# A change to a kernel

A Trainium2 kernel in raw Bass. Each change is traced through the code before it is run; then its result is given, and at the end why.

## The inputs

From the reference program:

~~~python
D_MODEL = 1024
BATCH = 1
SEQ = 512
DEPTH = 2
DEC_BATCH = 8
DEC_SEQ = 4
PAST_LEN = 4096
PAGE_SIZE = 128
D_FF = 2816
ML_HEADS = 4
ML_DK = 128
ML_DV = D_MODEL // ML_HEADS
GLA_HEADS = 4
GLA_DK = 128
GLA_DV = D_MODEL // GLA_HEADS
GLA_RANK = 16
GLA_TAU = 16.0
LRU_WIDTH = D_MODEL
LRU_BLOCKS = 8
LRU_BW = LRU_WIDTH // LRU_BLOCKS
LRU_C = 8.0
CONV_W = 4
CHUNK = 64
N_BRANCH = 3
EPS = 1e-6
ML_QK = ML_HEADS * ML_DK
GLA_QK = GLA_HEADS * GLA_DK
SPLITS = (ML_QK, ML_QK, D_MODEL, D_MODEL, 2 * ML_HEADS, GLA_QK, GLA_QK, D_MODEL, D_MODEL, GLA_RANK, LRU_WIDTH, LRU_WIDTH, N_BRANCH * D_MODEL)
D_IN = ML_QK * 2 + D_MODEL * 2 + 2 * ML_HEADS + GLA_QK * 2 + D_MODEL * 2 + GLA_RANK + LRU_WIDTH * 2 + N_BRANCH * D_MODEL
kernel_name = 'hybrid_mlstm_gla_rglru_macaron_step'
F32 = jnp.float32
~~~

The reference program's inputs, by name, type and shape:

~~~text
x_prompt: float32 [1, 512, 1024]
x_sample: float32 [8, 4, 1024]
state_mlstm_C: float32 [2, 8, 4, 256, 128]
state_mlstm_n: float32 [2, 8, 4, 128]
state_mlstm_m: float32 [2, 8, 4]
state_gla_S: float32 [2, 8, 4, 128, 256]
state_lru_h: float32 [2, 8, 1024]
state_lru_conv: float32 [2, 8, 3, 1024]
norm_ffn1: float32 [2, 1024]
w_ffn1_in: float32 [2, 1024, 5632]
w_ffn1_out: float32 [2, 2816, 1024]
norm_mix: float32 [2, 1024]
w_in: float32 [2, 1024, 11288]
b_ml_if: float32 [2, 8]
g_ml_norm: float32 [2, 1024]
w_gla_lr2: float32 [2, 16, 512]
b_gla_gate: float32 [2, 512]
g_gla_norm: float32 [2, 1024]
w_conv: float32 [2, 4, 1024]
b_conv: float32 [2, 1024]
w_lru_a: float32 [2, 8, 128, 128]
b_lru_a: float32 [2, 1024]
w_lru_i: float32 [2, 8, 128, 128]
b_lru_i: float32 [2, 1024]
lru_lambda: float32 [2, 1024]
w_out: float32 [2, 1024, 1024]
norm_ffn2: float32 [2, 1024]
w_ffn2_in: float32 [2, 1024, 5632]
w_ffn2_out: float32 [2, 2816, 1024]
norm_final: float32 [1024]
~~~

## The kernel

This version passes the check below. Parts that the changes do not touch are left out, as marked.

~~~python
from contextlib import ExitStack
import concourse.bass as bass
from concourse import mybir
F32 = mybir.dt.float32
F32R = mybir.dt.float32r
I32 = mybir.dt.int32
ALU = mybir.AluOpType
ACT = mybir.ActivationFunctionType
ds = bass.ds
P = 128
D = 1024
KT = D // P
DEPTH = 2
T = 512
SEQS, TS = 8, 4
# ... lines 16 to 19 left out
HEADS = 4
DK = 128
DV = D // HEADS
# ... lines 23 to 26 left out
LEVELS = [64, 32, 16, 8, 4, 2, 1]
NL = len(LEVELS)
NLS = 2
FF_HALVES = [12, 10]
# ... lines 31 to 33 left out
FFN_TILES = 2 * sum(FF_HALVES) + 2 * KT
# ... lines 35 to 37 left out
GATE_TILES = 2
MIX_TILES = GATE_TILES + 2 * HEADS * HEAD_TILES + KT // 2 * LRU_TILES
OUT_BLOCKS, OUT_TILES = KT // 2, KT
# ... lines 41 to 44 left out
TILE_MIX = FFN_TILES
TILE_OUT = TILE_MIX + MIX_TILES
TILE_FFN2 = TILE_OUT + OUT_TILES
LAYER_TILES = TILE_FFN2 + FFN_TILES
V_MIX, V_FFN2, V_NEXT, V_GML, V_GGLA = 0, 8, 16, 24, 32
V_CONV, V_BCONV, V_BA, V_BI, V_LAM, V_BGLA = 40, 72, 80, 88, 96, 104
V_COLS = 108
V_FIRST = DEPTH * V_COLS
V_ALL = V_FIRST + KT
GATE_W = KT * P
# ... lines 55 to 61 left out
        self.eng, self.sem, self.ready, self.n = eng, sem, ready, 0
# ... lines 63 to 72 left out
    def link(self, ins):
        self.n += 1
        ins.then_inc(self.sem, 1)
        self.eng.wait_ge(self.sem, self.n)
CONST_LOADS = 9
def trunk(nc, x_T, w_up1, w_down1, w_mix, w_gates, w_o, w_up2, w_down2, vec, b_if, w_lr2, w_ra, w_ri, consts, level_masks,
          m0, c0, n0, s0, h0, conv0, o_y, o_pc, o_pm, o_ps, o_ph, o_pconv,
          o_sc, o_sn, o_sm, o_ss, o_sh, o_sconv, rows_dram):
    with ExitStack() as ctx:
        def sb(name, shape, dt=F32, where=ctx):
            return where.enter_context(nc.sbuf_tensor(name, shape, dt))
        def sem(name):
            return ctx.enter_context(nc.semaphore(name))
        x = sb("x", [P, KT, N])
        xh = sb("xh", [P, KT, N], F32R)
        xl = sb("xl", [P, KT, N], F32R)
# ... lines 89 to 92 left out
        V = sb("vectors", [P, V_ALL])
# ... lines 94 to 100 left out
        xg = sb("xg", [P, N])
# ... lines 102 to 107 left out
        masks = sb("masks", [P, NL, P], I32)
# ... lines 109 to 114 left out
        t8 = sb("t8", [P, SEQS])
# ... lines 116 to 119 left out
        gwh, gwl = (t[:, FF_HALVES[1]:FF_HALVES[0], :].rearrange("p t n -> p (t n)")[:, 0:GATE_W] for t in (hh, hl))
# ... lines 121 to 127 left out
        qT = sb("qT", [P, N], where=heads)
# ... lines 129 to 131 left out
        seven = sb("seven", [P, NL, N], where=heads)
# ... lines 133 to 151 left out
        lxs = sb("lxs", [P, 2, SEQS, TS + 3], where=lru)
        xc = sb("xc", [P, 2, N], where=lru)
        ii = sb("ii", [P, 2, N], where=lru)
        tt = sb("tt", [P, 2, N], where=lru)
# ... lines 156 to 160 left out
        cv0 = sb("cv0", [P, KT, SEQS, 3], where=lru)
# ... lines 162 to 165 left out
        lru.close()
        def psum(name, shape):
            return ctx.enter_context(nc.psum_tensor(name, shape, F32))
# ... lines 169 to 175 stand in the diff
        tile_done = sem("tile_done")
        tile_free = sem("tile_free")
# ... lines 178 to 183 stand in the diff
        c8_ready = sem("c8_ready")
        c8_in = sem("c8_in")
        gate_loaded = sem("gate_loaded")
# ... lines 187 to 210 left out
        l_vec, l_w = sem("l_vectors_loaded"), sem("l_weights_loaded")
# ... lines 212 to 214 left out
        m_ready = sem("m_ready")
# ... lines 216 to 219 left out
        glr = xg[64:80, :]
        kh, bc, eb = sq, acc, sd
        rr, aa = sd, (sq, xg)
        def halves(ap):
            return ap.rearrange("p (a b) -> p a b", a=2)
        def banks(p):
            return p[:, :, 0:HALF]
        block = ctx.enter_context(nc.Block())
        @block.sync
        def _(sp):
            sp.dma_start(V[:], vec).then_inc(vec_loaded, 16)
# ... lines 231 to 234 left out
            def ffn(L, first, w_up, w_down, gates=False):
                n = L * LAYER_BLOCKS + first
                up = down = 0
                for half, tiles in enumerate(FF_HALVES):
                    if gates and half == 1:
                        sp.dma_start(gstage[:], w_gates[L]).then_inc(gate_loaded, 16)
                    with sp.Fori(0, tiles // 2) as i:
                        for j in range(2):
                            load(i * 2 + (n + j), j, w_up[L, i * 2 + (up + j)])
                    n = n + tiles
                    up += tiles
                    with sp.Fori(0, KT // 2) as i:
                        for j in range(2):
                            load(i * 2 + (n + j), j, w_down[L, i * 2 + (down + j), :, 0:tiles * P])
                    n = n + KT
                    down += KT
            sp.wait_ge(init_done, 1)
            with sp.Fori(0, DEPTH) as L:
                ffn(L, 0, w_up1, w_down1, gates=True)
# ... lines 254 to 259 left out
                ffn(L, BLK_FFN2, w_up2, w_down2)
# ... lines 261 to 266 left out
        def _(pool):
# ... lines 268 to 273 left out
            def split(half_n, through, slot, width):
# ... lines 275 to 279 left out
                pool.tensor_tensor(wl[:, slot, 0:width], stage[:, slot, 0:width],
                                   wh[:, slot, 0:width].bitcast(F32), ALU.subtract).then_inc(split_done, 1)
            def run(L, first, blocks, width, first_tile, tiles_each, ahead, before=None):
                half = L * (LAYER_BLOCKS // 2) + first // 2
                t = L * LAYER_TILES + first_tile
                last = t if before is None else L * LAYER_TILES + before
# ... lines 286 to 292 left out
            def gate_weights(L, free):
                pool.wait_ge(gate_loaded, L * 16 + 16)
                pool.wait_ge(tile_done, L * LAYER_TILES + (free + 2))
                chain.restart()
                chain.link(pool.tensor_tensor(gwh, gstage[:], spread(zero_t[:], 1, GATE_W), ALU.add))
                pool.tensor_tensor(gwl, gstage[:], gwh.bitcast(F32), ALU.subtract).then_inc(gate_split, 1)
            def ffn(L, first, first_tile, ahead, gates=False):
                for half, tiles in enumerate(FF_HALVES):
                    run(L, first, tiles, 2 * D, first_tile, 2, ahead)
                    if gates and half == 1:
                        gate_weights(L, first_tile)
                    run(L, first + tiles, KT, tiles * P, first_tile + 2 * tiles, 1, 2)
                    ahead = 1
                    first += tiles + KT
                    first_tile += 2 * tiles + KT
            pool.wait_ge(init_done, 1)
            with pool.Fori(0, DEPTH) as L:
                ffn(L, 0, 0, 1, gates=True)
                run(L, BLK_MIX, MIX_BLOCKS, 2 * D, TILE_MIX + GATE_TILES, 2, 1, before=FFN_TILES)
                run(L, BLK_OUT, OUT_BLOCKS, 2 * D, TILE_OUT, 2, 2)
                ffn(L, BLK_FFN2, TILE_FFN2, 2)
            chain.end()
        @block.tensor
        def _(pe):
            def three_pass(out, lhs, rhs, first, last):
                (lh, ll), (rh, rl) = lhs, rhs
                for a, b, f, z in ((lh, rh, first, False), (ll, rh, False, False), (lh, rl, False, last)):
# ... lines 320 to 322 left out
                pe.wait_ge(split_done, n + 3)
            def tile(t, slot, k_tiles, width, col, act=(xh, xl), weights=(wh, wl), late=None, fresh=None,
                     count=1):
# ... lines 326 to 333 stand in the diff
                    mm = three_pass(lambda h: p[:, h, 0:HALF],
                                    [lambda h, w=w: w[:, c0_:c0_ + P] for w in weights],
                                    [lambda h, a=a: a[:, k, h * HALF:(h + 1) * HALF] for a in act],
                                    k == 0, k == k_tiles - 1)
                mm.then_inc(tile_done, count)
# ... lines 339 to 343 left out
            def ffn_in_block(L, n, t, j, norm=None):
                block_ready(n)
                tile(t, 0, KT, 2 * P, 0, weights=(wh[:, j], wl[:, j]), fresh=norm)
                if norm is not None:
                    pe.wait_ge(acc_ready, norm)
                    norm_squares().then_inc(norm_sum, 1)
                tile(t + 1, 1, KT, 2 * P, P, weights=(wh[:, j], wl[:, j]))
            def ffn(L, first, first_tile, h_base, norm):
                n = L * LAYER_BLOCKS + first
                t = L * LAYER_TILES + first_tile
                hd = L * (2 * sum(FF_HALVES)) + h_base
                for half, tiles in enumerate(FF_HALVES):
                    start = 0
                    if half == 0:
                        for j in range(2):
                            ffn_in_block(L, n + j, t + 2 * j, j, norm if j == 0 else None)
                        start = 1
                    with pe.Fori(start, tiles // 2) as i:
                        for j in range(2):
                            ffn_in_block(L, i * 2 + (n + j), i * 4 + (t + 2 * j), j)
                    n, t, hd = n + tiles, t + 2 * tiles, hd + tiles
# ... lines 365 to 373 stand in the diff
                    pe.wait_ge(tile_free, t + which + 1)
                    for c, tok in enumerate(starts):
                        out = pair[which][:, c // 2, c % 2 * DV:(c % 2 + 1) * DV]
                        for k in range(KT):
                            for a, b, f, z in ((xh, wh, k == 0, False), (xl, wh, False, False),
                                               (xh, wl, False, k == KT - 1)):
# ... lines 380 to 382 left out
            def pair_block(n, t, j, after_first=None):
                block_ready(n)
                tile(t, 0, KT, 2 * P, 0, weights=(wh[:, j], wl[:, j]))
                if after_first:
                    after_first()
# ... lines 388 to 394 stand in the diff
                for c in range(NC + 1):
                    tok = c * C if c < NC else N - C
# ... lines 397 to 413 left out
            def mlstm_head(L, i):
                B = L * HEADS + i
                n = L * LAYER_BLOCKS + i * HEAD_BLOCKS + BLK_MIX
                t = L * LAYER_TILES + i * HEAD_TILES + (TILE_MIX + GATE_TILES)
                taken = L * (8 * HEADS) + i * 4 + 1
# ... lines 419 to 425 stand in the diff
                for c in range(NC):
                    sl = slice(c * C, (c + 1) * C)
                    pe.matmul(Q[:, 0, sl], kT[:, sl], qT[:, sl], start=True, stop=True)
                for c in range(NC):
                    sl = slice(c * C, (c + 1) * C)
                    pe.transpose(Q[:, 1, sl], kT[:, sl], ident[:])
                sm = slice(T, N)
                pe.matmul(Q[0:NS, 2, 0:NS], kT[:, sm], qT[:, sm], start=True, stop=True)
# ... lines 434 to 444 left out
                def over_chunks(v):
                    vs = slice(v * P, (v + 1) * P)
                    for c in range(NC):
                        sl = slice(c * C, (c + 1) * C)
# ... lines 449 to 476 left out
            def gla_head(L, i):
                B = L * HEADS + i
                n = L * LAYER_BLOCKS + i * HEAD_BLOCKS + (BLK_MIX + HEADS * HEAD_BLOCKS)
                t = L * LAYER_TILES + i * HEAD_TILES + (TILE_MIX + GATE_TILES + HEADS * HEAD_TILES)
                pe.wait_ge(b_lr, B * 16 + 16)
                pe.wait_ge(root_done, L * (2 * HEADS) + HEADS + 1 + i)
                for h in range(2):
                    mm = pe.matmul(Q[:, h, 0:HALF], lr2[64:80, :], xg[64:80, h * HALF:(h + 1) * HALF],
# ... lines 485 to 489 left out
                sm = slice(T, N)
# ... lines 491 to 494 left out
                def scores():
                    pe.wait_ge(b_fac, B + 1)
                    for r in range(NL + 1):
                        q = ring(r)
                        for c in range(NC):
                            sl = slice(c * C, (c + 1) * C)
                            lhs, rhs = (kT[:, sl], qT[:, sl]) if r == 0 else (seven[:, r - 1, sl], seven[:, r - 1, sl])
                            mm = pe.matmul(Q[:, q, sl], lhs, rhs, start=True, stop=True)
                        mm.then_inc(b_ring, 1)
                    q = ring(NL + 1)
                    for c in range(NC):
                        sl = slice(c * C, (c + 1) * C)
                        mm = pe.transpose(Q[:, q, sl], kh[:, sl], ident[:])
                    mm.then_inc(b_ring, 1)
                    q = ring(NL + 2)
                    pe.transpose(Q[0:NS, q, P:2 * P], kh[:, sm], ident[:])
                    pe.matmul(Q[0:NS, q, 0:NS], kT[:, sm], qT[:, sm], start=True, stop=True)
                    for e in range(NLS):
                        lv = seven[:, NL - NLS + e, sm]
# ... lines 514 to 519 left out
                def outputs():
# ... lines 521 to 526 left out
                    for v in range(2):
                        vs = slice(v * P, (v + 1) * P)
                        for c in range(NC):
                            sl = slice(c * C, (c + 1) * C)
# ... lines 531 to 544 left out
            def lru_pair(L, i, j2):
                pr = L * (KT // 2) + i * 2 + j2
                n = L * LAYER_BLOCKS + i * 6 + (BLK_MIX + 2 * HEADS * HEAD_BLOCKS + 3 * j2)
                t = L * LAYER_TILES + i * 12 + (TILE_MIX + GATE_TILES + 2 * HEADS * HEAD_TILES + 6 * j2)
# ... lines 549 to 563 left out
            with pe.Fori(0, DEPTH) as L:
                ffn(L, 0, 0, 0, L * (3 * KT) + KT)
# ... lines 566 to 572 left out
                    lru_pair(L, i, 1)
                with pe.Fori(0, OUT_BLOCKS // 2) as i:
                    for j in range(2):
# ... lines 576 to 585 stand in the diff
        @block.scalar
# ... lines 587 to 593 stand in the diff
                act.dma_start(dst[:], consts[0:dst.shape[0], col:col + width]).then_inc(const_loaded, 16)
                col += width
            act.dma_start(masks[:], level_masks).then_inc(const_loaded, 16)
            act.dma_start(bif[:], b_if).then_inc(const_loaded, 16)
            act.dma_start(m0t[:], m0).then_inc(const_loaded, 16)
            def ln_1p_exp_neg_abs(dst, src, done):
# ... lines 600 to 607 stand in the diff
            act.wait_ge(const_loaded, 16 * CONST_LOADS)
            for l in range(DEPTH):
                ln_1p_exp_neg_abs(c8[:, l * KT:(l + 1) * KT],
                                  V[:, l * V_COLS + V_LAM:l * V_COLS + V_LAM + KT], c8_in)
            def norm_root(k, tokens_too=False):
                act.wait_ge(norm_sum, k + 1)
                if tokens_too:
                    act.activation(sdT[:], Q[:, 2, 0:NC + 1], ACT.Sqrt, bias=eps_t[:], scale=1.0 / D)
                act.activation(halves(sd[:]), banks(Q[:, 0:2]), ACT.Sqrt, bias=eps_t[:],
# ... lines 617 to 626 stand in the diff
                    with act.Fori(0, tiles // 2) as i:
                        for j in range(2):
                            tile_taken(i * 4 + (t + 2 * j))
                            act.activation(sg[:], gs[:], ACT.Silu).then_inc(silu_done, 1)
                    t = t + 2 * tiles
# ... lines 632 to 638 stand in the diff
                    tile_taken(t + v)
                    act.activation(Gm[:, v, :], tg[:], ACT.Sigmoid).then_inc(gate_act, 1)
                for v in range(2):
# ... lines 642 to 644 left out
            def head_root():
                act.activation(halves(hsq[:, 1, :]), banks(Q[:, 0:2]), ACT.Sqrt, bias=eps_t[:],
                               scale=1.0 / DV).then_inc(root_done, 1)
            def mlstm_head(L, i):
                B = L * HEADS + i
                t = L * LAYER_TILES + i * HEAD_TILES + (TILE_MIX + GATE_TILES)
                stored = L * (16 * STORES) + i * 48 + 32
                act.dma_start(RB.rearrange("p a b -> p (a b)"),
                              spread(rows_dram[ds(i, 1), :], 0, P)).then_inc(a_rows, 16)
# ... lines 654 to 660 left out
                for c in range(NC):
                    sl = slice(c * C, (c + 1) * C)
# ... lines 663 to 677 left out
            def gla_head(L, i, last=False):
                B = L * HEADS + i
                t = L * LAYER_TILES + i * HEAD_TILES + (TILE_MIX + GATE_TILES + HEADS * HEAD_TILES)
# ... lines 681 to 690 left out
                act.activation(seven[:, 0:NL - NLS, 0:T], seven[:, 0:NL - NLS, 0:T], ACT.Exp, scale=inv)
                act.activation(seven[:, NL - NLS:NL, :], seven[:, NL - NLS:NL, :], ACT.Exp, scale=inv)
                act.activation(eb[:], bc[:], ACT.Exp, scale=inv)
                act.activation(kh[:], kh[:], ACT.Exp, scale=inv).then_inc(b_exp, 1)
# ... lines 695 to 706 left out
            def lru_pair(L, i, j2):
                pr = L * (KT // 2) + i * 2 + j2
                t = L * LAYER_TILES + i * 12 + (TILE_MIX + GATE_TILES + 2 * HEADS * HEAD_TILES + 6 * j2)
                def gates(j):
                    k = pr * 2 + j
                    g = L * V_COLS + i * 4 + (2 * j2 + j)
                    act.wait_ge(l_ri, k + 1)
                    act.activation(halves(rr[:]), banks(Q[:, 0:2]), ACT.Sigmoid, bias=V[:, ds(g + V_BA, 1)])
                    act.activation(halves(ii[:, j]), banks(Q[:, 2:4]), ACT.Sigmoid,
                                   bias=V[:, ds(g + V_BI, 1)]).then_inc(l_sig, 1)
                    act.wait_ge(l_sig, k + 2)
                    c = L * KT + i * 4 + (2 * j2 + j)
                    act.activation(aa[j][:], rr[:], ACT.Exp, scale=c8[:, ds(c, 1)])
                    act.activation(tt[:, j], rr[:], ACT.Tanh, scale=nc8[:, ds(c, 1)]).then_inc(l_at, 1)
                    act.wait_ge(l_min, k + 1)
                    act.activation(tt[:, j], tt[:, j], ACT.Sqrt).then_inc(l_mult, 1)
# ... lines 723 to 727 left out
                gates(1)
                gelu(1)
                for v in range(2):
# ... lines 731 to 737 stand in the diff
                ln_1p_exp_neg_abs(merged[0:HEADS, 6, :], merged[0:HEADS, 5, :], gate_ln)
                act.wait_ge(rows_ready, L + 1)
                act.dma_start(rows_dram, merged[0:HEADS, 0:4, :].rearrange("h a b -> h (a b)")).then_inc(rows_stored, 16)
# ... lines 741 to 751 left out
                act.dma_start(h0t[:], h0[L]).then_inc(l_vec, 16)
                act.dma_start(cv0[:], conv0[L]).then_inc(l_vec, 16)
# ... lines 754 to 757 left out
                    lru_pair(L, i, 1)
                act.wait_ge(lru_done, L * (KT // 2) + KT // 2 + 1)
                for dst, src in ((o_ph[L], ph), (o_sh[L], sh), (o_pconv[L], pcv), (o_sconv[L], scv)):
# ... lines 761 to 768 stand in the diff
        def _(dve):
            chain = Chain(dve, dve_chain, init_done)
            link = chain.link
            tt_, ts_, stt = dve.tensor_tensor, dve.tensor_scalar, dve.scalar_tensor_tensor
            rs2 = halves(rstd[:])
            def tile_ready(t):
                dve.wait_ge(tile_done, t + 3)
            def take(t, slot, dst, scale=None):
                tile_ready(t)
                if scale is None:
                    ins = tt_(halves(dst), banks(pair[slot]), rs2, ALU.mult)
                else:
                    ins = stt(halves(dst), banks(pair[slot]), scale, rs2, ALU.mult, ALU.mult)
# ... lines 782 to 790 stand in the diff
            def residual(t, slot, m, scale):
                tile_ready(t)
                stt(halves(x[:, m, :]), banks(pair[slot]), scale, halves(x[:, m, :]),
                    ALU.mult, ALU.add).then_inc(tile_free, 1)
                dve.wait_ge(tile_free, t + 3)
# ... lines 796 to 802 left out
            def ffn(L, first_tile, h_base, norm, g_col):
                t = L * LAYER_TILES + first_tile
                hd = L * (2 * sum(FF_HALVES)) + h_base
                reciprocal_norm(norm)
                for half, tiles in enumerate(FF_HALVES):
                    with dve.Fori(0, tiles // 2) as i:
                        chain.restart()
                        for j in range(2):
                            tj = i * 4 + (t + 2 * j)
                            take(tj, 0, gs[:])
                            take(tj + 1, 1, us[:])
                            dve.wait_ge(silu_done, hd + i * 2 + (j + 1))
                            link(tt_(hp[:], sg[:], us[:], ALU.mult))
                            hi = hh[:, i * 2 + j, :]
                            link(dve.tensor_copy(hi, hp[:]))
                            tt_(hl[:, i * 2 + j, :], hp[:], hi.bitcast(F32), ALU.subtract).then_inc(h_done, 1)
                            dve.wait_ge(h_done, hd + i * 2 + (j + 1))
                    t, hd = t + 2 * tiles, hd + tiles
                    if half == 1:
                        clear_acc()
                    with dve.Fori(0, KT // 2) as i:
                        chain.restart()
                        for j in range(2):
                            residual(i * 2 + (t + j), j, i * 2 + j, 0.5)
                            if half == 1:
                                prepare(i * 2 + j, g_col + i * 2 + j, norm * KT + i * 2 + (KT + j))
                    t = t + KT
            dve.memset(t8[:], 0.0).then_inc(tile_free, 2)
            dve.wait_ge(tile_free, 2)
            dve.memset(t8[:], 0.0).then_inc(root_done, 1)
            dve.wait_ge(root_done, 1)
            dve.memset(t8[:], 0.0).then_inc(head_samples, 1)
            dve.wait_ge(head_samples, 1)
            dve.memset(t8[:], 0.0).then_inc(l_sig, 1)
            dve.wait_ge(l_sig, 1)
            dve.memset(t8[:], 0.0).then_inc(lru_done, 1)
# ... lines 839 to 845 stand in the diff
            for l in range(DEPTH):
                s_ = slice(l * KT, (l + 1) * KT)
                lam = V[:, l * V_COLS + V_LAM:l * V_COLS + V_LAM + KT]
                link(ts_(t8[:, 0:KT], lam, -1.0, 0.0, ALU.mult, ALU.max))
                link(tt_(t8[:, 0:KT], t8[:, 0:KT], c8[:, s_], ALU.add))
                link(ts_(c8[:, s_], t8[:, 0:KT], -8.0, None, ALU.mult))
                link(ts_(nc8[:, s_], t8[:, 0:KT], 8.0, None, ALU.mult))
# ... lines 853 to 862 stand in the diff
                link(stt(R[7], R[5], 0.0, R[6], ALU.min, ALU.subtract))
                link(dve.tensor_tensor_scan(R[5], reset[0:HEADS, :], R[7], 0.0, ALU.mult, ALU.add))
                link(tt_(R[3], R[4], R[5], ALU.subtract))
                m0_ = m0t[:, ds(L, 1), :].rearrange("p a s -> p (a s)")
                link(tt_(t8[0:HEADS, :], R[7][:, T:N:TS], m0_, ALU.add))
# ... lines 868 to 870 left out
                link(tt_(R[0][:, T:N:TS], R[4][:, T:N:TS], t8[0:HEADS, :], ALU.max))
                link(dve.tensor_tensor_scan(R[7], R[6], R[0], 0.0, ALU.add, ALU.max))
                link(ts_(R[2], R[7], -1.0, None, ALU.mult))
                link(tt_(R[0], R[5], R[7], ALU.subtract))
                link(dve.tensor_copy(R[1][:, 0:C], R[0][:, 0:C]))
                for c in range(1, NC):
                    link(ts_(R[1][:, c * C:(c + 1) * C], R[0][:, c * C:(c + 1) * C], R[7][:, c * C - 1:c * C],
# ... lines 878 to 885 left out
            def take_prompt_values(t):
                tile_ready(t)
                tt_(val[:, 0:NC, 0:DV], pair[0][:].rearrange("p a (b v) -> p (a b) v", b=2),
                    spread(rstdT[:, 0:NC].unsqueeze(2), 2, DV), ALU.mult).then_inc(tile_free, 1)
                dve.wait_ge(tile_free, t + 3)
            def take_sample_values(t):
                tile_ready(t)
                ts_(val[0:NS, NC, 0:DV], pair[1][C - NS:C, 0, 0:DV], rstdT[C - NS:C, NC:NC + 1], None,
                    ALU.mult).then_inc(tile_free, 1)
                dve.wait_ge(tile_free, t + 3)
            def take_gate(L, i, t, slot, v, acts, kind, g_col, between=None):
                take(t, slot, tg[:])
# ... lines 898 to 902 left out
                if kind == "branch":
                    link(stt(Gm[:, v, :], Gm[:, v, :], V[:, ds(g_col, 1)], tg[:], ALU.mult, ALU.mult))
            def states(c_, width, dec, b_of, up, done, base):
# ... lines 906 to 909 left out
                else:
                    ins = stt(Cst[:, c_, 0:width], Cst[:, c_ - 1, 0:width], dec(c_), src, ALU.mult, ALU.add)
                ins.then_inc(done, 1)
                dve.wait_ge(done, base + (c_ + 1))
            def sample_states(decay, pair_, b_, updated, B, number):
                dve.wait_ge(updated, B * 4 + (pair_ + 1))
                for e in range(2):
                    s_ = 2 * pair_ + e
                    k = T + s_ * TS + TS - 1
                    ins = stt(CS[:, s_, :], CS[:, s_, :], decay[:, k:k + 1], Q[:, b_, e * DV:(e + 1) * DV],
                              ALU.mult, ALU.add)
                ins.then_inc(head_samples, 1)
                dve.wait_ge(head_samples, number * 4 + (pair_ + 2))
# ... lines 923 to 926 left out
            def merge_head(i, first, number, done=None):
                dve.wait_ge(root_done, number + 2)
                link(dve.reciprocal(hsq[:, 1, :], hsq[:, 1, :]))
                r = spread(hsq[:, 1, :].unsqueeze(1), 1, 2)
                mo_ = merged[:, ds(i * 2, 2), :]
                if first:
                    link(tt_(mo_, Hh[:], r, ALU.mult))
                else:
                    link(tt_(Hh[:], Hh[:], r, ALU.mult))
                    ins = tt_(mo_, mo_, Hh[:], ALU.add)
                    if done is None:
                        link(ins)
                    else:
                        ins.then_inc(done, 1)
            def mlstm_head(L, i, first=False):
                B = L * HEADS + i
                number = L * (2 * HEADS) + i
                t = L * LAYER_TILES + i * HEAD_TILES + (TILE_MIX + GATE_TILES)
                acts = L * (8 * HEADS) + i * 4
                gcol = L * V_COLS + i * 2 + V_GML
                chain.restart()
                take(t, 0, qT[:])
                take(t + 1, 1, kT[:], DK ** -0.5)
                dve.wait_ge(a_si, B + 1)
                link(tt_(qs[:], qT[:], SI, ALU.mult))
# ... lines 952 to 963 left out
                link(tt_(Kw[:], Q[:, 1, :].rearrange("p (c t) -> p c t", c=NC),
                         spread(exv[:, :, C - 1:C], 2, P), ALU.mult))
# ... lines 966 to 979 stand in the diff
                    link(stt(tg[:, sl], den, -1.0, EM[:, sl], ALU.mult, ALU.max))
                    link(tt_(tg[:, sl], tg[:, sl], den, ALU.max))
# ... lines 982 to 991 left out
                for v in range(2):
                    ins = stt(halves(Hh[:, v, :]), banks(Q[:, 0:2]), -1.0 / DV, halves(Hh[:, v, :]), ALU.mult, ALU.add)
                ins.then_inc(a_hc, 1)
                sample_states(SI, 0, 2, a_us, B, number)
                sample_states(SI, 1, 3, a_us, B, number)
# ... lines 997 to 999 left out
                sample_states(SI, 2, 2, a_us, B, number)
                sample_states(SI, 3, 3, a_us, B, number)
            def gla_head(L, i, first=False):
                B = L * HEADS + i
                number = L * (2 * HEADS) + i + HEADS
                t = L * LAYER_TILES + i * HEAD_TILES + (TILE_MIX + GATE_TILES + HEADS * HEAD_TILES)
                acts = L * (8 * HEADS) + i * 4 + 4 * HEADS
                gcol = L * V_COLS + i * 2 + V_GGLA
                chain.restart()
                dve.wait_ge(b_z, B + 1)
# ... lines 1010 to 1021 stand in the diff
                    ev = seven[:, l, 0:m_].rearrange("p (n a h) -> p n a h", a=2, h=h_)
                    mid = spread(bv[:, :, 0, h_ - 1:h_], 2, h_)
                    tt_(ev[:, :, 1, :], bv[:, :, 1, :], mid, ALU.subtract)
                    ins = tt_(ev[:, :, 0, :], mid, bv[:, :, 0, :], ALU.subtract)
# ... lines 1026 to 1028 left out
                tt_(kh[:, 0:T].rearrange("p (c t) -> p c t", c=NC), spread(bp[:, :, C - 1:C], 2, C), bp, ALU.subtract)
                tt_(kh[:, T:N].rearrange("p (c t) -> p c t", c=SEQS), spread(bs[:, :, TS - 1:TS], 2, TS), bs,
                    ALU.subtract).then_inc(b_diff, 1)
                take(t + 1, 1, kT[:])
                dve.wait_ge(b_exp, B + 1)
                for l in range(NL):
                    if l == NL // 2:
                        take_prompt_values(t + 2)
                    h_ = LEVELS[l]
                    m_ = N if l >= NL - NLS else T
                    ev = seven[:, l, 0:m_].rearrange("p (n a h) -> p n a h", a=2, h=h_)
                    for a, src in ((1, qT), (0, kT)):
                        sv = src[:, 0:m_].rearrange("p (n a h) -> p n a h", a=2, h=h_)
                        tt_(ev[:, :, a, :], ev[:, :, a, :], sv[:, :, a, :], ALU.mult)
                tt_(qs[:], qT[:], eb[:], ALU.mult)
                link(tt_(kh[:], kh[:], kT[:], ALU.mult))
                take_sample_values(t + 3)
                dve.memset(t8[:], 0.0).then_inc(b_fac, 1)
# ... lines 1047 to 1060 left out
                for r in range(NL + 1):
# ... lines 1062 to 1067 left out
                for e in range(NLS):
                    link(dve.copy_predicated(As, masks[0:NS, NL - NLS + e, 0:NS], Q[0:NS, 1, (e + 1) * NS:(e + 2) * NS]))
# ... lines 1070 to 1074 left out
                merge_head(HEADS - 1 if first else i - 1, first, number - 1)
# ... lines 1076 to 1079 left out
                sample_states(eb, 0, 3, b_us, B, number)
                square_sum(b_sq, B, b_sqs)
                take_gate(L, i, t + 7, 1, 1, acts + 3, "branch", gcol + 1,
                          between=lambda: (sample_states(eb, 1, 2, b_us, B, number),
                                           sample_states(eb, 2, 3, b_us, B, number)))
                sample_states(eb, 3, 2, b_us, B, number)
                link(tt_(Hh[:], Hh[:], Gm[:], ALU.mult))
            def lru_pair(L, i, j2):
                pr = L * (KT // 2) + i * 2 + j2
                t = L * LAYER_TILES + i * 12 + (TILE_MIX + GATE_TILES + 2 * HEADS * HEAD_TILES + 6 * j2)
                chain.restart()
                def at(j):
                    return i * 4 + (2 * j2 + j)
                def take_x(j):
# ... lines 1094 to 1104 stand in the diff
                    w = [V[:, ds(col + (V_CONV + KT * a), 1)] for a in range(4)]
                    b = V[:, ds(col + V_BCONV, 1)]
                    ts_(xc[:, j, 0:T], lxp[:, j, 0:T], w[0], b, ALU.mult, ALU.add)
                    link(ts_(xs, lxs[:, j, :, 0:TS], w[0], b, ALU.mult, ALU.add))
                    for a in range(1, 4):
                        stt(xc[:, j, 0:T], lxp[:, j, a:a + T], w[a], xc[:, j, 0:T], ALU.mult, ALU.add)
                        ins = stt(xs, lxs[:, j, :, a:a + TS], w[a], xs, ALU.mult, ALU.add)
# ... lines 1112 to 1114 left out
                    dve.tensor_copy(pcv[:, at(j), :], lxp[:, j, T:T + 3])
                    dve.tensor_copy(scv[:, at(j), :, :], lxs[:, j, :, TS:TS + 3])
                def recur(j):
# ... lines 1118 to 1120 left out
                    stt(tt[:, j], hseq[:, j, :], 1.0, tt[:, j], ALU.add, ALU.mult).then_inc(l_min, 1)
                    link(tt_(ii[:, j], ii[:, j], xc[:, j, :], ALU.mult))
                    dve.wait_ge(l_mult, k + 1)
                    link(dve.memset(tt[:, j, 0:1], 1.0))
                    link(tt_(ii[:, j], ii[:, j], tt[:, j], ALU.mult))
                    starts = slice(T, N, TS)
                    link(tt_(t8[:], aa[j][:, starts], h0t[:, at(j), :], ALU.mult))
                    link(tt_(ii[:, j, starts], ii[:, j, starts], t8[:], ALU.add))
                    link(dve.memset(aa[j][:, starts], 0.0))
                    link(dve.tensor_tensor_scan(hseq[:, j, :], aa[j][:], ii[:, j], 0.0, ALU.mult, ALU.add))
                    dve.tensor_copy(ph[:, ds(at(j), 1)], hseq[:, j, T - 1:T])
                    link(dve.tensor_copy(sh[:, at(j), :], hseq[:, j, T + TS - 1:N:TS]))
                def take_y(v):
                    take(t + 2 + v, v, lyg[:, v, :])
                take_x(0)
                conv(0)
                take_x(1)
                conv(1)
# ... lines 1139 to 1147 stand in the diff
                    link(tt_(tt[:, v], tt[:, v], merged[:, at(v), :], ALU.add))
                    link(dve.tensor_copy(mh[:, at(v), :], tt[:, v]))
                    tt_(ml[:, at(v), :], tt[:, v], mh[:, at(v), :].bitcast(F32), ALU.subtract).then_inc(m_ready, 1)
                    dve.wait_ge(m_ready, pr * 2 + (v + 1))
                dve.memset(t8[:], 0.0).then_inc(lru_done, 1)
# ... lines 1153 to 1158 stand in the diff
                dve.wait_ge(rows_ready, L + 1)
                chain.restart()
                link(dve.memset(val[:, :, DV:DV + P], 1.0))
                mlstm_head(L, 0, first=True)
# ... lines 1163 to 1165 left out
                gla_head(L, 0, first=True)
                chain.hold()
                with dve.Fori(1, HEADS) as i:
                    gla_head(L, i)
# ... lines 1170 to 1176 stand in the diff
                    lru_pair(L, i, 1)
                clear_acc()
                with dve.Fori(0, KT // 2) as i:
                    chain.restart()
                    for j in range(2):
                        residual(L * LAYER_TILES + i * 2 + (TILE_OUT + j), j, i * 2 + j, 1.0)
                        prepare(i * 2 + j, L * V_COLS + i * 2 + (V_FFN2 + j), L * (3 * KT) + i * 2 + (2 * KT + j))
                dve.wait_ge(state_stored, L * (16 * STORES) + 16 * STORES)
                ffn(L, TILE_FFN2, sum(FF_HALVES), L * 3 + 2, L * V_COLS + V_NEXT)
            reciprocal_norm(3 * DEPTH)
            chain.end()
            for m in range(KT):
                g = (DEPTH - 1) * V_COLS + V_NEXT + m
                stt(x[:, m, :], x[:, m, :], V[:, g:g + 1], rstd[:], ALU.mult, ALU.mult).then_inc(y_ready, 1)
def _layout(inputs):
# ... lines 1192 to 1196 left out
    out["x_T"] = xs.T.reshape(KT, P, N).transpose(1, 0, 2)
# ... lines 1198 to 1200 left out
    def down(w):
        w = w.reshape(DEPTH, FF // P, P, KT, P).transpose(0, 3, 2, 1, 4)
        b = np.zeros((DEPTH, 2 * KT, P, FF_HALVES[0] * P), f)
        first = 0
        for h, n in enumerate(FF_HALVES):
            b[:, h * KT:(h + 1) * KT, :, 0:n * P] = w[:, :, :, first:first + n].reshape(DEPTH, KT, P, n * P)
            first += n
# ... lines 1208 to 1213 left out
    qk, g8, r16 = HEADS * DK, 2 * HEADS, a["w_gla_lr2"].shape[1]
# ... lines 1215 to 1217 left out
    for q, k, v, o, br in ((mq, mk, mv, mo, 0), (gq, gk, gv, gg, 1)):
        for h in range(HEADS):
            c1, c2 = slice(h * DK, (h + 1) * DK), slice(h * DV, (h + 1) * DV)
            order += [q[..., c1], k[..., c1], v[..., c2], o[..., c2], mg[..., br * D + h * DV:br * D + (h + 1) * DV]]
    for j in range(KT // 2):
        c2 = slice(j * 2 * P, (j + 1) * 2 * P)
# ... lines 1224 to 1238 left out
    out["w_lr2"] = a["w_gla_lr2"].reshape(DEPTH, r16, HEADS, DK).transpose(0, 2, 1, 3)
# ... lines 1240 to 1295 left out
~~~

## The check

Each version is built for the chip and then run in the instruction-level simulator with its race detector on. The run must end, and the outputs must be finite and agree with the reference within bounds. A version can fail by a data race, a semaphore race, a deadlock, NaN or inf, wrong values, a read of memory that it has not written, or a refusal by the build. The simulator fills memory that was never written with NaN and refuses most reads of bytes that still belong to an earlier tile.

## Change 1, to the kernel above

~~~diff
--- before.py
+++ after.py
@@ -169,7 +169,7 @@
         pair = [psum("stream_a", [P, 2, 512]), psum("stream_b", [P, 2, 512])]
         Q = psum("mix", [P, 4, 512])
         const_loaded = sem("const_loaded")
-        x_loaded = sem("x_loaded")
+        x_loaded = [sem("x_loaded_0"), sem("x_loaded_1")]
         vec_loaded = sem("vec_loaded")
         block_loaded = [sem("block_loaded_0"), sem("block_loaded_1")]
         split_done = sem("split_done")
@@ -178,6 +178,7 @@
         silu_done = sem("silu_done")
         h_done = sem("h_done")
         sq_ready = sem("sq_ready")
+        xh_ready = sem("xh_ready")
         acc_ready = sem("acc_ready")
         norm_sum = sem("norm_sum")
         sd_ready = sem("sd_ready")
@@ -326,8 +327,8 @@
                 p = pair[slot]
                 pe.wait_ge(tile_free, t + 1)
                 for k in range(k_tiles):
-                    if late and k == k_tiles - 1:
-                        late()
+                    if late and k >= k_tiles - 2:
+                        late(k_tiles - 1 - k)
                     if fresh is not None:
                         pe.wait_ge(acc_ready, fresh - (k_tiles - 1 - k))
                     c0_ = k * width + col
@@ -365,9 +366,8 @@
                     with pe.Fori(0, KT // 2) as i:
                         for j in range(2):
                             block_ready(i * 2 + (n + j))
-                            pe.wait_ge(h_done, hd - 1)
                             tile(i * 2 + (t + j), j, tiles, P, 0, act=(hh, hl), weights=(wh[:, j], wl[:, j]),
-                                 late=lambda: pe.wait_ge(h_done, hd))
+                                 late=lambda left: pe.wait_ge(h_done, hd - left))
                     n, t = n + KT, t + KT
             def value_tiles(t, j):
                 for which, starts in enumerate(([c * C for c in range(NC)], [N - C])):
@@ -388,7 +388,7 @@
                 tile(t + 1, 1, KT, 2 * P, P, weights=(wh[:, j], wl[:, j]))
             def gate_block(L):
                 pe.wait_ge(gate_split, L + 1)
-                tile(L * LAYER_TILES + TILE_MIX, 0, KT, P, 0, weights=(gwh, gwl), count=GATE_TILES,
+                tile(L * LAYER_TILES + (TILE_MIX + 1), 1, KT, P, 0, weights=(gwh, gwl), count=GATE_TILES,
                      fresh=L * (3 * KT) + 2 * KT)
                 pe.wait_ge(acc_ready, L * (3 * KT) + 2 * KT)
                 norm_squares()
@@ -419,7 +419,7 @@
                 pair_block(n, t, 0)
                 block_ready(n + 1)
                 value_tiles(t + 2, 1)
-                pe.wait_ge(tile_free, t + 6)
+                pe.wait_ge(tile_free, t + 4)
                 pe.wait_ge(a_rows, B * 16 + 16)
                 pe.wait_ge(root_done, L * (2 * HEADS) + i + 1)
                 pe.wait_ge(head_samples, taken)
@@ -576,10 +576,9 @@
                         n = L * LAYER_BLOCKS + i * 2 + (BLK_OUT + j)
                         t = L * LAYER_TILES + i * 4 + (TILE_OUT + 2 * j)
                         block_ready(n)
-                        pe.wait_ge(m_ready, L * KT + (KT - 1))
                         for e in range(2):
                             tile(t + e, e, KT, 2 * P, e * P, act=(mh, ml), weights=(wh[:, j], wl[:, j]),
-                                 late=lambda: pe.wait_ge(m_ready, L * KT + KT))
+                                 late=lambda left: pe.wait_ge(m_ready, L * KT + (KT - left)))
                 ffn(L, BLK_FFN2, TILE_FFN2, sum(FF_HALVES), L * (3 * KT) + 3 * KT)
             pe.wait_ge(acc_ready, DEPTH * 3 * KT + KT)
             norm_squares().then_inc(norm_sum, 1)
@@ -587,7 +586,10 @@
         def _(act):
             chain = Chain(act, act_chain, init_done)
             act.wait_ge(init_done, 1)
-            act.dma_start(x[:], x_T).then_inc(x_loaded, 16)
+            act.wait_ge(vec_loaded, 16)
+            for h in range(2):
+                ks = slice(h * (KT // 2), (h + 1) * (KT // 2))
+                act.dma_start(x[:, ks, :], x_T[:, ks, :]).then_inc(x_loaded[h], 16)
             col = 0
             for dst in (ident, ones, neg_p, neg_s, seqm, reset):
                 width = dst.shape[1]
@@ -600,8 +602,12 @@
                 chain.link(act.activation(dst, src, ACT.Abs))
                 chain.link(act.activation(dst, dst, ACT.Exp, scale=-1.0))
                 act.activation(dst, dst, ACT.Ln, bias=one_t[0:dst.shape[0], :]).then_inc(done, 1)
-            act.wait_ge(x_loaded, 16)
+            def high_part(m, g_col):
+                act.activation(xh[:, m, :], x[:, m, :], ACT.Copy, scale=V[:, ds(g_col, 1)]).then_inc(xh_ready, 1)
+            act.wait_ge(vec_loaded, 16)
             for m in range(KT):
+                act.wait_ge(x_loaded[m // (KT // 2)], 16)
+                high_part(m, V_FIRST + m)
                 if m:
                     act.wait_ge(acc_ready, m)
                 act.activation(sq[:], x[:, m, :], ACT.Square).then_inc(sq_ready, 1)
@@ -617,10 +623,11 @@
                                scale=1.0 / D).then_inc(sd_ready, 1)
             def tile_taken(t):
                 act.wait_ge(tile_free, t + 3)
-            def squares(t, m):
+            def squares(t, m, g_col):
                 tile_taken(t)
+                high_part(m, g_col)
                 act.activation(sq[:], x[:, m, :], ACT.Square).then_inc(sq_ready, 1)
-            def ffn(L, first_tile, norm):
+            def ffn(L, first_tile, norm, g_col):
                 t = L * LAYER_TILES + first_tile
                 norm_root(norm)
                 for half, tiles in enumerate(FF_HALVES):
@@ -632,7 +639,7 @@
                     if half == 1:
                         with act.Fori(0, KT // 2) as i:
                             for j in range(2):
-                                squares(i * 2 + (t + j), i * 2 + j)
+                                squares(i * 2 + (t + j), i * 2 + j, g_col + i * 2 + j)
                     t = t + KT
             def gate_tiles(t):
                 for v in range(2):
@@ -731,7 +738,7 @@
                     tile_taken(t + 4 + v)
                     act.activation(tt[:, v], tt[:, v], ACT.Sigmoid).then_inc(l_act, 1)
             with act.Fori(0, DEPTH) as L:
-                ffn(L, 0, L * 3)
+                ffn(L, 0, L * 3, L * V_COLS + V_MIX)
                 norm_root(L * 3 + 1, tokens_too=True)
                 chain.restart()
                 act.wait_ge(gate_in, L + 1)
@@ -761,8 +768,9 @@
                     act.dma_start(dst, src[:]).then_inc(state_stored, 16)
                 with act.Fori(0, KT // 2) as i:
                     for j in range(2):
-                        squares(L * LAYER_TILES + i * 2 + (TILE_OUT + j), i * 2 + j)
-                ffn(L, TILE_FFN2, L * 3 + 2)
+                        squares(L * LAYER_TILES + i * 2 + (TILE_OUT + j), i * 2 + j,
+                                L * V_COLS + i * 2 + (V_FFN2 + j))
+                ffn(L, TILE_FFN2, L * 3 + 2, L * V_COLS + V_NEXT)
             chain.end()
             norm_root(3 * DEPTH)
         @block.vector
@@ -782,9 +790,8 @@
                 ins.then_inc(tile_free, 1)
                 dve.wait_ge(tile_free, t + 3)
             def prepare(m, g_col, n_sq):
-                link(ts_(xg[:], x[:, m, :], V[:, ds(g_col, 1)], None, ALU.mult))
-                link(dve.tensor_copy(xh[:, m, :], xg[:]))
-                tt_(xl[:, m, :], xg[:], xh[:, m, :].bitcast(F32), ALU.subtract)
+                dve.wait_ge(xh_ready, n_sq + 1)
+                stt(xl[:, m, :], x[:, m, :], V[:, ds(g_col, 1)], xh[:, m, :].bitcast(F32), ALU.mult, ALU.subtract)
                 dve.wait_ge(sq_ready, n_sq + 1)
                 tt_(acc[:], acc[:], sq[:], ALU.add).then_inc(acc_ready, 1)
                 dve.wait_ge(acc_ready, n_sq + 1)
@@ -839,7 +846,6 @@
             dve.wait_ge(lru_done, 1)
             clear_acc()
             dve.wait_ge(vec_loaded, 16)
-            dve.wait_ge(x_loaded, 16)
             for m in range(KT):
                 prepare(m, V_FIRST + m, m)
             dve.wait_ge(c8_in, DEPTH)
@@ -853,10 +859,10 @@
             def gate_rows(L):
                 R = [merged[0:HEADS, r, :] for r in range(KT)]
                 tile_ready(L * LAYER_TILES + (TILE_MIX + 1))
-                g = banks(pair[0])
+                g = banks(pair[1])
                 link(tt_(halves(R[4]), g[0:HEADS], rs2[0:HEADS], ALU.mult))
                 link(tt_(halves(R[5]), g[32:32 + HEADS], rs2[32:32 + HEADS], ALU.mult))
-                tt_(halves(glr), g[64:80], rs2[64:80], ALU.mult).then_inc(tile_free, GATE_TILES)
+                tt_(halves(glr), g[64:80], rs2[64:80], ALU.mult).then_inc(tile_free, 1)
                 link(ts_(R[4], R[4], bif[:, ds(L, 1), 0], None, ALU.add))
                 ts_(R[5], R[5], bif[:, ds(L, 1), 1], None, ALU.add).then_inc(gate_in, 1)
                 dve.wait_ge(gate_ln, L + 1)
@@ -966,14 +972,14 @@
                 link(dve.tensor_copy(Kts[:], Q[0:NS, 2, NS:NS + P]))
                 tt_(Kws[:], spread(Kts[:].unsqueeze(1), 1, SEQS),
                     spread(Ex[0:NS, T + TS - 1:N:TS].unsqueeze(2), 2, P), ALU.mult).then_inc(a_kw, 1)
-                if not first:
-                    merge_head(i - 1, True, number - 1)
                 dve.wait_ge(a_cs, B * 32 + 32)
                 link(tt_(qn[:].rearrange("p (s t) -> p s t", t=TS), qs[:, T:N].rearrange("p (s t) -> p s t", t=TS),
                          spread(nS[:, 0, :].unsqueeze(2), 2, TS), ALU.mult))
                 take_gate(L, i, t + 4, 0, 0, acts, "sigmoid", None)
                 for c in range(NC):
                     states(c, DV + P, lambda c: SI[:, c * C + C - 1:(c + 1) * C], lambda c: c, a_u, a_c, B * NC)
+                if not first:
+                    merge_head(i - 1, True, number - 1)
                 take_gate(L, i, t + 5, 1, 1, acts + 1, "sigmoid", None)
                 dve.wait_ge(a_den, B + 1)
                 for sl, den in ((slice(0, T), Q[:, 2, :]), (slice(T, N), Q[:, 3, 2 * NS:3 * NS])):
@@ -1010,12 +1016,11 @@
                 z, l_, la = seven[:, 0, :], seven[:, 1, :], seven[:, 2, :]
                 ts_(halves(z), banks(Q[:, 0:2]), V[:, ds(L * V_COLS + i + V_BGLA, 1)], None,
                     ALU.add).then_inc(b_zin, 1)
+                take(t, 0, qT[:], DK ** -0.5)
                 dve.wait_ge(b_ln, B + 1)
                 link(stt(la, z, 0.0, l_, ALU.min, ALU.subtract))
                 link(dve.tensor_tensor_scan(bc[:], reset[:], la, 0.0, ALU.mult, ALU.add))
                 for l in range(NL):
-                    if l == NL // 2:
-                        take(t, 0, qT[:], DK ** -0.5)
                     h_ = LEVELS[l]
                     m_ = N if l >= NL - NLS else T
                     bv = bc[:, 0:m_].rearrange("p (n a h) -> p n a h", a=2, h=h_)
@@ -1094,11 +1099,12 @@
                     tile_ready(t + j)
                     tt_(lxp[:, j, 3:3 + HALF], pair[j][:, 0, 0:HALF], rstd[:, 0:HALF], ALU.mult)
                     tt_(lxp[:, j, 3 + HALF:3 + T], pair[j][:, 1, 0:T - HALF], rstd[:, HALF:T], ALU.mult)
-                    dve.tensor_copy(lxs[:, j, :, 0:3], cv0[:, at(j), :, :])
                     tt_(lxs[:, j, :, 3:3 + TS],
                         pair[j][:, 1, T - HALF:HALF].rearrange("p (s t) -> p s t", t=TS),
                         rstd[:, T:N].rearrange("p (s t) -> p s t", t=TS), ALU.mult).then_inc(tile_free, 1)
                     dve.wait_ge(tile_free, t + (j + 3))
+                    dve.wait_ge(l_vec, L * 32 + 32)
+                    link(dve.tensor_copy(lxs[:, j, :, 0:3], cv0[:, at(j), :, :]))
                 def conv(j):
                     col = L * V_COLS + i * 4 + (2 * j2 + j)
                     xs = xc[:, j, T:N].rearrange("p (s t) -> p s t", t=TS)
@@ -1139,9 +1145,11 @@
                 take_y(0)
                 recur(0)
                 take_y(1)
+                take(t + 4, 0, tt[:, 0])
                 recur(1)
                 for v in range(2):
-                    take(t + 4 + v, v, tt[:, v])
+                    if v:
+                        take(t + 5, 1, tt[:, 1])
                     dve.wait_ge(l_act, pr * 4 + (3 + v))
                     link(tt_(tt[:, v], tt[:, v], lyg[:, v, :], ALU.mult))
                     link(tt_(tt[:, v], tt[:, v], hseq[:, v, :], ALU.mult))
@@ -1153,6 +1161,8 @@
                 dve.wait_ge(lru_done, pr + 2)
             with dve.Fori(0, DEPTH) as L:
                 ffn(L, 0, 0, L * 3, L * V_COLS + V_MIX)
+                dve.memset(t8[:], 0.0).then_inc(tile_free, 1)
+                dve.wait_ge(tile_free, L * LAYER_TILES + (TILE_MIX + 3))
                 reciprocal_norm(L * 3 + 1)
                 link(dve.reciprocal(rstdT[:], sdT[:]))
                 gate_rows(L)
@@ -1170,7 +1180,6 @@
                 chain.restart()
                 merge_head(HEADS - 1, False, L * (2 * HEADS) + (2 * HEADS - 1), heads_done)
                 dve.wait_ge(heads_done, L + 1)
-                dve.wait_ge(l_vec, L * 32 + 32)
                 link(dve.memset(lxp[:, :, 0:3], 0.0))
                 with dve.Fori(0, KT // 4) as i:
                     lru_pair(L, i, 0)
~~~

### Trace

1. Hunks in order.
- `x_loaded` becomes two semaphores, and `xh_ready` is new.
- `tile` calls `late` at the last two k. The down and OUT tiles lose their early `h_done`/`m_ready` waits.
- The gate tile moves to index TILE_MIX+1, slot 1, `pair[1]`.
- The mLSTM PE wait drops from t+6 to t+4.
- ACT loads x in halves after `vec_loaded` and writes `xh` by a scaled Copy. `squares` and `ffn` take `g_col`.
- `prepare` computes `xl` with one stt, and DVE's `x_loaded` wait goes.
- `gate_rows` reads `pair[1]` and frees 1, and a memset after the first ffn frees the other.
- `merge_head` moves after `states`.
- GLA's qT take moves before `b_ln`.
- The cv0 copy moves after the x take, with the `l_vec` wait beside it.
- The take of tile t+4 moves before `recur(1)`.

2. Start of x. ACT waits `init_done`, then `vec_loaded` 16. SP issues V as its first line, so no cycle appears. Each half has its own semaphore, and m=0..3 wait on [0], m=4..7 on [1], each to 16. DVE no longer waits for x, but it reads `x[:, m, :]` only after `xh_ready` ≥ m+1, and that increment rides on ACT's Copy, which follows the x wait. V is waited on by both engines.

3. `xh_ready` counts. ACT adds 8 at the start and 24 per layer. DVE's `n_sq` is m at the start. In ffn1 it is 24L+8+m, in OUT 24L+16+m, in ffn2 (norm 3L+2) 24L+24+m. For L=1 the last is 55, wait 56 = 8+48. Columns agree: V_MIX, V_FFN2+m, V_NEXT on both engines, V_FIRST+m first.

4. Can ACT overwrite `xh` while PE reads it? `squares` first waits `tile_free` t+3, incremented by `residual` after `tile_done`. That tile is a down or OUT tile, reading hh/hl or mh/ml, and PE matmuls complete in order, so all `xh` readers are past. PE sees the new `xh` through ACT → `xh_ready` → DVE → `acc_ready`. A later residual that rewrites x[m] follows DVE's waits for both `xh_ready` and `sq_ready`. In `squares`, `sq` itself is rewritten only after the next `tile_free`, which follows the wait on the previous `acc_ready`.

5. Operands. The Copy reads SBUF fp32 with a [P,1] scale, and ScalarE takes scale as a per-partition pointer. The Trainium skill notes special operand handling for Copy without giving a prohibition, so a small build risk remains. The stt has two SBUF tensors and V, all from partition 0. `xl = x*g - xh` keeps the split identity, because `xh` is read back as stored. `xg` loses its full write, yet `glr` writes rows 64:80 before PE reads them, and `aa[1]` is fully written by Exp.

6. Down tiles: is anything read before it is ready? Half 0 has 12 tiles, so k=10 waits hd-1, k=11 waits hd. k=0..9 rely on `tile_free` t+1, meaning tile t-2 was freed. That is the last hidden tile's `gs` take, which DVE performs after waiting for h_done hd-1. Eleven hidden tiles are therefore ready. In half 1, with 10 tiles, the same argument gives nine.

7. OUT tiles. Tile TILE_OUT waits for tile TILE_OUT-2 to be freed, which is t+4 of the last lru pair. Even in its earlier place, that take follows the previous pair's `m_ready` wait for 6. Thus k=0..5 are written, k=6 waits KT-1, k=7 waits KT.

8. Gate tile, L=0. After ffn1, `tile_free` = TILE_MIX+2, and that is what the gate tile with index TILE_MIX+1 waits for, so tile TILE_MIX-1, last user of slot 1, is gone. The matmul adds 2 to `tile_done`, giving TILE_MIX+4, which `tile_ready(TILE_MIX+1)` wants. The memset raises `tile_free` to TILE_MIX+3, matching its wait. Head tile TILE_MIX+2 may then enter `pair[0]`, last read at tile TILE_MIX-2, while DVE reads `pair[1]`. Head tile +3 in slot 1 waits TILE_MIX+4, reached by the gate rows' increment. The layer total is unchanged, so L=1 lines up. Both increments are DVE's, in order.

9. mLSTM wait t+4. Takes of t and t+1 raise `tile_free` to t+4, so qT and kT exist. Does PE later read `val` early? DVE's value takes stand in left-out lines. The preceding version held all score matmuls until t+6, so DVE had to take both value tiles before any wait for scores; otherwise that version would hang. Any score-derived increment that lets PE use `val` therefore follows them. Q's old readers are covered by `root_done` and `head_samples`, which stay; for i=0 the norm roots precede DVE's `take` through `sd_ready`.

10. Moved merge. It reads Hh and `hsq[:, 1]` of the previous head. The first printed overwrites, the Hh update before `a_hc` and ACT's root after it, come later. The intervening `take_gate` touches tg and Gm, `states` touches Cst. The `root_done` it needs was already required by PE before this head's scores, so no cycle is made.

11. GLA take. `b_z` from PE has been waited for, and PE issued it after the previous head's qT reads, so overwriting qT is safe. Tile t needs `tile_free` t+1, not `b_ln`. `z` still returns through `b_zin` and `b_ln` before DVE reads it. Lines 485-489 are left out, but the printed tile waits show no dependence on the log.

12. lru. `l_vec` gets 32 per layer, and the wait of L*32+32 stands directly before the cv0 copy, thus before `h0t` in `recur`. The link orders the copy before `conv`. The removed early wait leaves the `lxp` memset and x writes ahead of it. `lxp` shares space with head buffers, so could an unfinished store still read there? The layout and the store lines are left out; PE's and DVE's own head reads are past by `heads_done` and the lru tiles. This remains an exposure, not a finding.

13. Take of t+4 before `recur(1)`. `tt[:, 0]` was last used in `recur(0)`, whose reads are linked; `recur(1)` uses index 1 only. PE's t+4 needs t+2 freed, done by `take_y(0)`. ACT runs gates(1) and gelu(1) first, needing `l_min` from `recur(1)` and tile t+3, both supplied without the sigmoid. `l_act` waits 3 and 4 still match, and slot 1's take follows `recur(1)`.

14. Weighing. No printed line yields a failure. The riskiest new access is ACT's write of `xh`, closed by `tile_taken(t)` and by `dve.wait_ge(xh_ready, n_sq + 1)`. What remains open is the unseen layout behind the lxp memset and the Copy's pointer scale. The forecast is a pass.

Verdict before the run: it passes the check (chance of passing: 79 in 100).

### Result

The version passed the check.

## Why change 1 passed

A near version failed with a semaphore race:

~~~text
SemaphoreRace: Activation (I-5560) waits for semaphore $101 x_loaded >= 16, which can be met by Activation (I-5547) (incremented it to 16) and also by Activation (I-5548) (incremented it to 32): on hardware the wait may pass after either.
~~~

From that version to this one:

~~~diff
--- before.py
+++ after.py
@@ -170,5 +170,5 @@
         Q = psum("mix", [P, 4, 512])
         const_loaded = sem("const_loaded")
-        x_loaded = sem("x_loaded")
+        x_loaded = [sem("x_loaded_0"), sem("x_loaded_1")]
         vec_loaded = sem("vec_loaded")
         block_loaded = [sem("block_loaded_0"), sem("block_loaded_1")]
@@ -588,6 +588,7 @@
             act.wait_ge(init_done, 1)
             act.wait_ge(vec_loaded, 16)
-            for k in range(0, KT, KT // 2):
-                act.dma_start(x[:, k:k + KT // 2, :], x_T[:, k:k + KT // 2, :]).then_inc(x_loaded, 16)
+            for h in range(2):
+                ks = slice(h * (KT // 2), (h + 1) * (KT // 2))
+                act.dma_start(x[:, ks, :], x_T[:, ks, :]).then_inc(x_loaded[h], 16)
             col = 0
             for dst in (ident, ones, neg_p, neg_s, seqm, reset):
@@ -606,5 +607,5 @@
             act.wait_ge(vec_loaded, 16)
             for m in range(KT):
-                act.wait_ge(x_loaded, 16 * (m // (KT // 2)) + 16)
+                act.wait_ge(x_loaded[m // (KT // 2)], 16)
                 high_part(m, V_FIRST + m)
                 if m:
@@ -1104,5 +1105,5 @@
                     dve.wait_ge(tile_free, t + (j + 3))
                     dve.wait_ge(l_vec, L * 32 + 32)
-                    dve.tensor_copy(lxs[:, j, :, 0:3], cv0[:, at(j), :, :])
+                    link(dve.tensor_copy(lxs[:, j, :, 0:3], cv0[:, at(j), :, :]))
                 def conv(j):
                     col = L * V_COLS + i * 4 + (2 * j2 + j)
~~~

The easiest place to break is the start of `x`. It now arrives in two DMAs issued back to back, and ACT reads the first half while the second may still be in flight. What keeps it right is one semaphore per half: `.then_inc(x_loaded[h], 16)` with `act.wait_ge(x_loaded[m // (KT // 2)], 16)`. Each semaphore gets a single 16, so the wait for m=0 to 3 can be met only by the first half and that for m=4 to 7 only by the second.

The near version put both halves on one `x_loaded` and waited for `16 * (m // (KT // 2)) + 16`. The message names that wait, I-5560 for 16, and the two DMAs, I-5547 (to 16) and I-5548 (to 32), either of which could meet it. The rule comes from the message and from the Trainium skill's DMA page: a DMA's 16 is the sum of engine completions, so two DMAs in flight on one semaphore can fill a count of 16 together before the first has landed. The effect on a chip was not run.

DVE dropped its own `x_loaded` wait. `dve.wait_ge(xh_ready, n_sq + 1)` replaces it, since each `xh_ready` increment rides on an ACT Copy issued after the matching wait.

The trace in hindsight. The forecast was right. Step 2 decided it: it names a separate semaphore for each half, each waited on to 16, and follows DVE's order through `xh_ready`. The recounts agree: 56 = 8+48 for `xh_ready`, TILE_MIX+4 for `tile_done`, eleven hidden tiles ready before a 12-tile down pass. The run settles for build and simulator step 5's doubt about a pointer scale on Copy, and shows no race in the simulator for step 12's doubt about the shared `lxp` space. Steps 9, 11 and 12 rested partly on left-out lines; step 9 inferred the place of the value takes from the earlier version having run to its end.

To carry over. When one load is split into several DMAs in flight together, and a reader waits for only the first part, check that each part has its own semaphore; a wait for a partial count on a shared one can be met by the other part. Check too that an engine whose load wait was removed still gets the order through a later semaphore.
